# A change to a kernel

A Trainium2 kernel in Tile. Each change is traced through the code before it is run; then its result is given, and at the end why.

## The inputs

From the reference program:

~~~python
D_MODEL = 1024
BATCH = 1
SEQ = 512
DEPTH = 1
D_FF = 2816
PLE_DIM = 256
HG_HEADS = 4
HG_KDIM = 128
HG_VDIM = 128
HG_FDIM = HG_HEADS * HG_KDIM
HG_WIDTH = HG_HEADS * HG_VDIM
CHUNK = 64
MLA_HEADS = 4
Q_LORA = 256
KV_LORA = 128
NOPE_DIM = 128
ROPE_DIM = 64
V_DIM = 128
QK_DIM = NOPE_DIM + ROPE_DIM
MLA_WIDTH = MLA_HEADS * V_DIM
QBLOCK = 128
ROPE_THETA = 10000.0
MIX_WIDTH = HG_WIDTH + MLA_WIDTH
IN_SIZES = (HG_FDIM, HG_FDIM, HG_WIDTH, HG_WIDTH, Q_LORA, KV_LORA, ROPE_DIM)
IN_WIDTH = sum(IN_SIZES)
EPS = 1e-6
kernel_name = "hymba_hgrn2_mla_macaron_ple"
_drawn_inputs = setup_inputs
def setup_inputs(seed: int = 0) -> dict:
    key = jax.random.key(seed)
    ks = jax.random.split(key, 24)
    def w(k, shape, fan_in):
        return jax.random.normal(k, shape, jnp.float32) * fan_in ** -0.5
    def gain(k, shape):
        return 1.0 + 0.02 * jax.random.normal(k, shape, jnp.float32)
    offsets = jax.random.randint(ks[2], (BATCH, 1), 0, 1024, dtype=jnp.int32)
    positions = offsets + jnp.arange(SEQ, dtype=jnp.int32)[None, :]
    return {
        "x": jax.random.normal(ks[0], (BATCH, SEQ, D_MODEL), jnp.float32),
        "p": jax.random.normal(ks[1], (DEPTH, BATCH, SEQ, PLE_DIM), jnp.float32),
        "positions": positions,
        "ln_ffn1": gain(ks[3], (DEPTH, D_MODEL)),
        "w1_gate": w(ks[4], (DEPTH, D_MODEL, D_FF), D_MODEL),
        "w1_up": w(ks[5], (DEPTH, D_MODEL, D_FF), D_MODEL),
        "w1_down": w(ks[6], (DEPTH, D_FF, D_MODEL), D_FF),
        "ln_mix": gain(ks[7], (DEPTH, D_MODEL)),
        "w_in": w(ks[8], (DEPTH, D_MODEL, IN_WIDTH), D_MODEL),
        "hg_lb_logits": 0.5 * jax.random.normal(ks[9], (DEPTH + 1, HG_FDIM), jnp.float32),
        "hg_out_norm": gain(ks[10], (DEPTH, HG_HEADS, HG_VDIM)),
        "q_a_norm": gain(ks[11], (DEPTH, Q_LORA)),
        "w_q_up": w(ks[12], (DEPTH, Q_LORA, MLA_HEADS * QK_DIM), Q_LORA),
        "kv_a_norm": gain(ks[13], (DEPTH, KV_LORA)),
        "w_kv_up": w(ks[14], (DEPTH, KV_LORA, MLA_HEADS * (NOPE_DIM + V_DIM)), KV_LORA),
        "w_out": w(ks[15], (DEPTH, MIX_WIDTH, D_MODEL), MIX_WIDTH),
        "ln_ffn2": gain(ks[16], (DEPTH, D_MODEL)),
        "w2_gate": w(ks[17], (DEPTH, D_MODEL, D_FF), D_MODEL),
        "w2_up": w(ks[18], (DEPTH, D_MODEL, D_FF), D_MODEL),
        "w2_down": w(ks[19], (DEPTH, D_FF, D_MODEL), D_FF),
        "ln_ple": gain(ks[20], (DEPTH, D_MODEL)),
        "w_ple_gate": w(ks[21], (DEPTH, D_MODEL, D_MODEL), D_MODEL),
        "w_ple_proj": w(ks[22], (DEPTH, PLE_DIM, D_MODEL), PLE_DIM),
        "ln_final": gain(ks[23], (D_MODEL,)),
    }
def setup_inputs(seed=0):
    import zlib
    import numpy as np
    out = dict(_drawn_inputs(seed))
    spreads = {}
    factors = {'ln_ffn1': 6.205,
     'ln_mix': 3.751,
     'hg_out_norm': 23.882,
     'q_a_norm': 8.0,
     'kv_a_norm': 8.0,
     'ln_ffn2': 21.571,
     'ln_ple': 200.0,
     'ln_final': 24.603,
     'w_ple_gate': 30.568,
     'p': 8.0,
     'w_ple_proj': 8.0}
    for name, (base, spread) in spreads.items():
        noise = np.random.default_rng([zlib.crc32(name.encode()), seed]).standard_normal(out[name].shape)
        drawn = base * np.exp(spread * noise) if base else spread * noise
        out[name] = __import__('jax').numpy.asarray(drawn.astype(out[name].dtype))
    for name, factor in factors.items():
        out[name] = (out[name] * factor).astype(out[name].dtype)
    return out
~~~

## The kernel

This version passes the check below.

~~~python
from contextlib import ExitStack
import numpy as np
import concourse.bass as bass
import concourse.tile as tile
from concourse import mybir
from concourse._compat import with_exitstack
from concourse.masks import make_identity
F32 = mybir.dt.float32
F32R = mybir.dt.float32r
I32 = mybir.dt.int32
U8 = mybir.dt.uint8
AF = mybir.ActivationFunctionType
ALU = mybir.AluOpType
PSUM = bass.MemoryType.PSUM
P = 128
T = 512
D = 1024
KD = D // P
DFF = 2816
KF = DFF // P
H = 4
EPS = 1e-6
QK_SCALE = 192 ** -0.5
NEG = -1.0e30
CH = 8
RAW = 16
V_LN1, V_LNM, V_HGN, V_QAN, V_KVAN, V_LN2, V_LNP, V_LNF, V_LB, V_INVF, V_SGN = (
    0, 8, 16, 20, 22, 23, 31, 39, 47, 55, 56)
NVEC = 57
class WStream:
    def __init__(self, nc, pool, dram, loads):
        self.nc, self.pool, self.dram = nc, pool, dram
        self.loads = list(loads)
        self.raws, self.ready, self.left = [], [], []
        self.n_load = self.n_piece = 0
        self.ahead = 1
    def load(self):
        start, n = self.loads.pop(0)
        t = self.pool.tile([P, RAW * P], F32, tag="wraw", name=f"wraw{self.n_load}", bufs=3)
        self.n_load += 1
        src = self.dram[start * P * P:(start + n) * P * P].rearrange("(p c) -> p c", p=P)
        self.nc.sync.dma_start(t[:, :n * P], src)
        self.raws += [(t, o, min(CH, n - o)) for o in range(0, n, CH)]
    def _piece(self):
        if not self.raws:
            self.load()
        raw, o, n = self.raws.pop(0)
        c = self.n_piece
        self.n_piece += 1
        hi = self.pool.tile([P, CH * P], F32R, tag="whi", name=f"whi{c}", bufs=3)
        lo = self.pool.tile([P, CH * P], F32R, tag="wlo", name=f"wlo{c}", bufs=3)
        self._split(raw, o, n, hi, lo)
        self.ready.append([(hi, lo, o, n) for o in range(n)])
    def _split(self, raw, o, n, hi, lo):
        src = raw[:, o * P:(o + n) * P]
        self.nc.scalar.activation(hi[:, :n * P], src, AF.Copy)
        self.nc.vector.tensor_tensor(lo[:, :n * P], src, hi[:, :n * P].bitcast(F32), op=ALU.subtract)
    def keep(self, new):
        if not self.raws:
            self.load()
        raw, o, n = self.raws.pop(0)
        n_now = CH // 2
        if n > n_now:
            self.raws.insert(0, (raw, o + n_now, n - n_now))
        hi, lo = new("kh", F32R), new("kl", F32R)
        self._split(raw, o, n_now, hi, lo)
        return [(hi[:, i * P:(i + 1) * P], lo[:, i * P:(i + 1) * P]) for i in range(n_now)]
    def next(self, n=1):
        if not self.left:
            while len(self.ready) < self.ahead and (self.raws or self.loads):
                self._piece()
            self.left = self.ready.pop(0)
        hi, lo, o, end = self.left[0]
        assert o + n <= end
        self.left = self.left[n:]
        s = slice(o * P, (o + n) * P)
        return hi[:, s], lo[:, s]
@with_exitstack
def block_kernel(ctx: ExitStack, tc: tile.TileContext, xT, pT, pos, wst, loads, vecs, cmask, tmask, outT):
    nc = tc.nc
    V, S, G, PE = nc.vector, nc.scalar, nc.gpsimd, nc.tensor
    const = ctx.enter_context(tc.tile_pool(name="const", bufs=1))
    wpool = ctx.enter_context(tc.tile_pool(name="w", bufs=1))
    slots = ctx.enter_context(tc.tile_pool(name="slots", bufs=1))
    tmp = ctx.enter_context(tc.tile_pool(name="tmp", bufs=1))
    ps = ctx.enter_context(tc.tile_pool(name="ps", bufs=1, space=PSUM))
    W = WStream(nc, wpool, wst, loads)
    count = [0]
    def nm(s):
        count[0] += 1
        return f"{s}_{count[0]}"
    def slot(name, dt=F32):
        return slots.tile([P, T], dt, tag="slot", name=nm(name), bufs=NSLOT)
    def tmpt(name, tag="tmp", bufs=4):
        return tmp.tile([P, T], F32, tag=tag, name=nm(name), bufs=bufs)
    def acc(name):
        return ps.tile([P, T], F32, tag="acc", name=nm(name), bufs=3)
    def tps(name):
        return ps.tile([P, T], F32, tag="t", name=nm(name), bufs=3)
    def aslot(name, dt=F32):
        return slots.tile([P, T], dt, tag="a", name=nm(name), bufs=8)
    def aux(name):
        return ps.tile([P, T], F32, tag="aux", name=nm(name), bufs=2)
    vec = const.tile([P, NVEC], F32, name="vec")
    h = [const.tile([P, T], F32, tag=f"h{k}", name=f"h{k}") for k in range(KD)]
    nc.sync.dma_start(vec, vecs)
    for k in range(KD):
        nc.sync.dma_start(h[k], xT[k * P:(k + 1) * P, :])
        if k in (0, 1, 2):
            W.load()
    ones = const.tile([P, 1], F32, name="ones")
    V.memset(ones, 1.0)
    ones_r = const.tile([P, P], F32R, name="ones_r")
    V.tensor_copy(ones_r, ones.broadcast_to([P, P]))
    warm = const.tile([P, 1], F32, name="warm")
    S.activation(warm, ones, AF.Silu)
    ident = const.tile([P, P], F32, name="ident")
    make_identity(nc, ident)
    cm = const.tile([P, P], F32, name="cm")
    nc.gpsimd.dma_start(cm, cmask)
    tm = const.tile([P, 5, 64], U8, name="tm")
    def vcol(c):
        return vec[:, c:c + 1]
    def mm3(out, a, b, start, stop):
        PE.matmul(out, a[0], b[0], start=start, stop=False)
        PE.matmul(out, a[0], b[1], start=False, stop=False)
        PE.matmul(out, a[1], b[0], start=False, stop=stop)
    def split(src, hi, lo, g=None):
        if g is None:
            S.activation(hi, src, AF.Copy)
            V.tensor_tensor(lo, src, hi.bitcast(F32), op=ALU.subtract)
        else:
            S.activation(hi, src, AF.Copy, scale=g)
            V.scalar_tensor_tensor(lo, src, g, hi.bitcast(F32), op0=ALU.mult, op1=ALU.subtract)
    def rsqrt_of(ss, n, width):
        v = tmp.tile([P, 16], F32, tag="rv", name=nm("rv"), bufs=2)[:, :n]
        V.tensor_scalar(v, ss, 1.0 / width, EPS, op0=ALU.mult, op1=ALU.add)
        y = tmp.tile([P, 16], F32, tag="ry", name=nm("ry"), bufs=2)[:, :n]
        yi = y.bitcast(I32)
        V.tensor_scalar(yi, v.bitcast(I32), 1, None, op0=ALU.logical_shift_right)
        V.tensor_scalar(yi, yi, -1.0, float(0x5F3759DF), op0=ALU.mult, op1=ALU.add)
        u = tmp.tile([P, 16], F32, tag="ru", name=nm("ru"), bufs=2)[:, :n]
        for _ in range(3):
            V.scalar_tensor_tensor(u, y, -0.5, y, op0=ALU.mult, op1=ALU.mult)
            V.tensor_tensor(u, u, v, op=ALU.mult)
            V.scalar_tensor_tensor(y, u, 1.5, y, op0=ALU.add, op1=ALU.mult)
        return y
    def col_sums(sqs, out):
        for j in range(sqs[0].shape[1] // P):
            for i, sq in enumerate(sqs):
                PE.matmul(out[:, j:j + 1], sq[:, j * P:(j + 1) * P], ones,
                          start=(i == 0), stop=(i == len(sqs) - 1))
    def broadcast_ps(r):
        n = r.shape[1]
        parts = tmp.tile([P, 8], F32R, tag="rp", name=nm("rp"), bufs=2)[:, :2 * n]
        V.tensor_copy(parts[:, :n], r)
        V.tensor_tensor(parts[:, n:], r, parts[:, :n].bitcast(F32), op=ALU.subtract)
        b = aux("rbp")
        for i in range(2):
            dg = tmp.tile([P, T], F32R, tag="tmp", name=nm("dg"), bufs=4)[:, :n * P]
            V.tensor_tensor(dg.rearrange("p (j t) -> p j t", j=n),
                            ident.unsqueeze(1).broadcast_to([P, n, P]),
                            parts[:, i * n:(i + 1) * n].bitcast(F32).unsqueeze(2).broadcast_to([P, n, P]), op=ALU.mult)
            PE.matmul(b[:, :n * P], ones_r, dg, start=(i == 0), stop=(i == 1))
        return b
    class Norm:
        def __init__(self, gcol):
            self.gcol, self.hi, self.lo, self.sum = gcol, [], [], None
        def add(self, k, square=True):
            hi = tmp.tile([P, T], F32R, tag=f"xh{k}", name=nm("xh"), bufs=1)
            lo = tmp.tile([P, T], F32R, tag=f"xl{k}", name=nm("xl"), bufs=1)
            split(h[k], hi, lo, vcol(self.gcol + k))
            self.hi.append(hi)
            self.lo.append(lo)
            if square:
                self.square(k)
        def square(self, k):
            if self.sum is None:
                self.sum = tmpt("ssum", tag="ssum", bufs=1)
                S.activation(self.sum, h[k], AF.Square)
            else:
                sq = tmpt("sq", tag="sq", bufs=2)
                S.activation(sq, h[k], AF.Square)
                V.tensor_tensor(self.sum, self.sum, sq, op=ALU.add)
        def finish(self):
            ss = aux("ss")
            col_sums([self.sum], ss)
            return rsqrt_of(ss[:, :4], 4, D)
        def x(self, k):
            return self.hi[k], self.lo[k]
    def row_bcast(r, tag):
        b = broadcast_ps(r)
        o = tmpt("rb", tag=tag, bufs=1) if tag == "rb" else slot(tag)
        S.activation(o, b, AF.Copy)
        return o
    def ffn(norm, next_norm, first=(), extra=None):
        a_hi, a_lo = [], []
        rb = None
        first = list(first)
        def product(new):
            if first:
                return first.pop(0)
            u = new("gu")
            for k in range(KD):
                mm3(u, W.next(), norm.x(k), k == 0, k == KD - 1)
            return u
        for f in range(KF):
            g = product(acc)
            u = product(tps)
            if rb is None:
                rb = row_bcast(norm.finish(), "rb")
            gs = tmpt("gs")
            V.tensor_tensor(gs, g, rb, op=ALU.mult)
            S.activation(gs, gs, AF.Silu)
            if f == KF - 1:
                S.activation(warm, gs[:, 0:1], AF.Sigmoid)
            a = tmpt("a")
            V.tensor_tensor(a, u, gs, op=ALU.mult)
            new = aslot if f < 4 else slot
            hi, lo = new("ah", F32R), new("al", F32R)
            split(a, hi, lo)
            a_hi.append(hi)
            a_lo.append(lo)
            if extra and f == 3:
                extra()
        for m in range(KD):
            d = acc("down")
            for f in range(KF):
                mm3(d, W.next(), (a_hi[f], a_lo[f]), f == 0, f == KF - 1)
            t = tmpt("dt")
            V.scalar_tensor_tensor(t, d, 0.5, rb, op0=ALU.mult, op1=ALU.mult)
            V.tensor_tensor(h[m], h[m], t, op=ALU.add)
            next_norm.add(m)
    tables = {}
    def make_tables():
        posi = tmpt("posi").bitcast(I32)
        nc.gpsimd.dma_start(posi, pos.partition_broadcast(P) if pos.ndim == 1 else pos.broadcast_to([P, T]))
        ang = tmpt("ang", tag="ssum", bufs=1)
        V.tensor_copy(ang, posi)
        V.tensor_scalar(ang, ang, vcol(V_INVF), None, op0=ALU.mult)
        C1 = 6.28125
        C2 = float(np.float32(2 * np.pi - C1))
        C2 = float(np.float32(np.round(C2 * 2 ** 21) / 2 ** 21))
        C3 = float(np.float32(2 * np.pi - C1 - C2))
        MAGIC = 12582912.0
        def sine(shift, name):
            kq = tmpt("kq")
            V.tensor_scalar(kq, ang, float(np.float32(1 / (2 * np.pi))), shift / 4.0, op0=ALU.mult, op1=ALU.add)
            V.tensor_scalar(kq, kq, MAGIC, None, op0=ALU.add)
            V.tensor_scalar(kq, kq, MAGIC, None, op0=ALU.subtract)
            r = tmpt("kr")
            V.scalar_tensor_tensor(r, kq, -C1, ang, op0=ALU.mult, op1=ALU.add)
            V.scalar_tensor_tensor(r, kq, -C2, r, op0=ALU.mult, op1=ALU.add)
            V.scalar_tensor_tensor(r, kq, -C3, r, op0=ALU.mult, op1=ALU.add)
            if shift:
                V.tensor_scalar(r, r, float(np.pi / 2), None, op0=ALU.add)
            V.tensor_scalar(r, r, 3.1415925, -3.1415925, op0=ALU.min, op1=ALU.max)
            o = const.tile([P, T], F32, tag=name, name=name)
            S.activation(o, r, AF.Sin)
            return o
        cos = sine(1, "cos")
        sin = sine(0, "sin")
        V.tensor_scalar(sin, sin, vcol(V_SGN), None, op0=ALU.mult)
        tmi = tmpt("tmi").bitcast(I32)[:, :5 * 64].rearrange("p (l t) -> p l t", l=5)
        nc.gpsimd.dma_start(tmi, tmask)
        V.tensor_copy(tm, tmi)
        lb = const.tile([P, H], F32, name="lb")
        oml = const.tile([P, H], F32, name="oml")
        l0, l1 = vec[:, V_LB:V_LB + H], vec[:, V_LB + H:V_LB + 2 * H]
        mx = const.tile([P, H], F32, name="lbm")
        e0 = const.tile([P, H], F32, name="lbe0")
        e1 = const.tile([P, H], F32, name="lbe1")
        V.tensor_tensor(mx, l0, l1, op=ALU.max)
        V.tensor_tensor(e0, l0, mx, op=ALU.subtract)
        V.tensor_tensor(e1, l1, mx, op=ALU.subtract)
        S.activation(e0, e0, AF.Exp)
        S.activation(e1, e1, AF.Exp)
        V.tensor_tensor(mx, e0, e1, op=ALU.add)
        V.reciprocal(mx, mx)
        V.tensor_tensor(lb, e0, mx, op=ALU.mult)
        V.tensor_scalar(oml, lb, -1.0, 1.0, op0=ALU.mult, op1=ALU.add)
        tables.update(cos=cos, sin=sin, lb=lb, oml=oml)
    n1 = Norm(V_LN1)
    first = [acc("gu"), tps("gu"), acc("gu")]
    for k in range(KD):
        n1.add(k, square=False)
        for u in first:
            mm3(u, W.next(), n1.x(k), k == 0, k == KD - 1)
    W.ahead = 3
    for k in range(KD):
        n1.square(k)
    nmix = Norm(V_LNM)
    ffn(n1, nmix, first, make_tables)
    cos, sin, lb, oml = (tables[n] for n in ("cos", "sin", "lb", "oml"))
    def project(name, out, n=2):
        u = acc(name)
        for k in range(KD):
            mm3(u, W.next(), nmix.x(k), k == 0, k == KD - 1)
            if k % n == n - 1:
                yield
        out(u)
    fs, ks, qs = [None] * H, [None] * H, [None] * H
    gg, xc, sqc = [], [], []
    rb = rc = None
    def out_f(hd):
        def out(u):
            nonlocal rb, rc
            if rb is None:
                rc = nmix.finish()
                rb = row_bcast(rc, "rb")
            t = tmpt("ft")
            V.tensor_tensor(t, u, rb, op=ALU.mult)
            f, kk = slot("f"), slot("k")
            S.activation(f, t, AF.Sigmoid)
            S.activation(kk, t, AF.Sigmoid, scale=-1.0)
            V.tensor_scalar(f, f, oml[:, hd:hd + 1], lb[:, hd:hd + 1], op0=ALU.mult, op1=ALU.add)
            V.tensor_scalar(kk, kk, oml[:, hd:hd + 1], None, op0=ALU.mult)
            fs[hd], ks[hd] = f, kk
        return out
    def out_q(hd):
        def out(u):
            qs[hd] = slot("q")
            V.tensor_tensor(qs[hd], u, rb, op=ALU.mult)
        return out
    def out_g(u):
        t = tmpt("gt")
        V.tensor_tensor(t, u, rb, op=ALU.mult)
        g = slot("gg")
        S.activation(g, t, AF.Silu)
        gg.append(g)
    def out_cq(u):
        c = tmpt("cqs")
        V.tensor_tensor(c, u, rb, op=ALU.mult)
        hi, lo = slot("ch", F32R), slot("cl", F32R)
        split(c, hi, lo, vcol(V_QAN + len(xc)))
        xc.append((hi, lo))
        sq = slot("cqq")
        S.activation(sq, c, AF.Square)
        sqc.append(sq)
    kvs = {}
    def out_ckv(u):
        c = tmpt("ckvs")
        V.tensor_tensor(c, u, rb, op=ALU.mult)
        hi, lo = slot("kvh", F32R), slot("kvl", F32R)
        split(c, hi, lo, vcol(V_KVAN))
        kvs["x"] = hi, lo
        kvs["sq"] = slot("ckvq")
        S.activation(kvs["sq"], c, AF.Square)
    def rope(u, r, out):
        a, b = tmpt("rpa"), tmpt("rpb")
        V.tensor_tensor(a, u, r, op=ALU.mult)
        for s in range(4):
            d = s ^ 1
            nc.sync.dma_start(b[d * 32:(d + 1) * 32, :], a[s * 32:(s + 1) * 32, :])
        V.tensor_tensor(out, a, cos, op=ALU.mult)
        V.tensor_tensor(b, b, sin, op=ALU.mult)
        V.tensor_tensor(out, out, b, op=ALU.add)
    def out_kr(u):
        kvs["rope"] = slot("krope")
        rope(u, rb, kvs["rope"])
    def chain(*gens):
        for g in gens:
            yield from g
    ad, ao1, ao2 = [None] * H, [None] * H, [None] * H
    tot, tots = [None] * H, [None] * H
    pairs = [None, None]
    def level0(hd):
        ad[hd] = aslot("ad")
        tot[hd] = fs[hd]
        tots[hd] = slot("tots")
        u = tps("s0")
        for c in range(4):
            cs = slice(c * P, (c + 1) * P)
            PE.matmul(u[:, cs], ks[hd][:, cs], qs[hd][:, cs], start=True, stop=True)
        V.tensor_tensor(qs[hd], qs[hd], fs[hd], op=ALU.mult)
        V.tensor_tensor(ad[hd].rearrange("p (c t) -> p c t", c=4), u.rearrange("p (c t) -> p c t", c=4),
                        ident.unsqueeze(1).broadcast_to([P, 4, P]), op=ALU.mult)
    def update(hd, m):
        q4 = qs[hd].rearrange("p (b two m) -> p b two m", two=2, m=m)
        k4 = ks[hd].rearrange("p (b two m) -> p b two m", two=2, m=m)
        t3 = tot[hd].rearrange("p (b two) -> p b two", two=2)
        nb = T // (2 * m)
        V.tensor_tensor(q4[:, :, 1, :], q4[:, :, 1, :], t3[:, :, 0:1].broadcast_to([P, nb, m]), op=ALU.mult)
        V.tensor_tensor(k4[:, :, 0, :], k4[:, :, 0, :], t3[:, :, 1:2].broadcast_to([P, nb, m]), op=ALU.mult)
        if nb > 1:
            nt = tots[hd][:, T - 2 * nb:T - nb]
            V.tensor_tensor(nt, t3[:, :, 0], t3[:, :, 1], op=ALU.mult)
            tot[hd] = nt
    def level(hd, lv):
        m = 1 << lv
        u = tps("sl")
        q4 = qs[hd].rearrange("p (c b two m) -> p c b two m", c=4, two=2, m=m)
        for c in range(4):
            if lv < 5:
                PE.matmul(u[:, c * 64:(c + 1) * 64], ks[hd][:, c * P:(c + 1) * P], q4[:, c, :, 1, :],
                          start=True, stop=True)
            else:
                for b in range(64 // m):
                    s = b * 2 * m
                    PE.matmul(u[s:s + m, c * 64 + b * m:c * 64 + (b + 1) * m], ks[hd][:, c * P + s:c * P + s + m],
                              q4[:, c, b, 1, :], start=True, stop=True)
        update(hd, m)
        if lv < 5:
            a5 = ad[hd].rearrange("p (c b two m) -> p c b two m", c=4, two=2, m=m)
            mask = tm[:, lv, :].rearrange("p (b m) -> p b m", m=m).unsqueeze(1)
            V.copy_predicated(a5[:, :, :, 1, :], mask.broadcast_to([P, 4, 64 // m, m]),
                              u[:, :256].rearrange("p (c b m) -> p c b m", c=4, m=m))
        else:
            a5 = ad[hd].rearrange("p (c b two m) -> p c b two m", c=4, two=2, m=m)
            u4 = u[:, :256].rearrange("p (c b m) -> p c b m", c=4, m=m)
            for b in range(64 // m):
                rows = slice(b * 2 * m, b * 2 * m + m)
                S.activation(a5[rows, :, b, 1, :], u4[rows, :, b, :], AF.Copy)
    def level128(hd):
        u = tps("sb")
        PE.matmul(u[:, 0:P], ks[hd][:, 0:P], qs[hd][:, P:2 * P], start=True, stop=True)
        PE.matmul(u[:, P:2 * P], ks[hd][:, 2 * P:3 * P], qs[hd][:, 3 * P:4 * P], start=True, stop=True)
        update(hd, P)
        if pairs[hd // 2] is None:
            pairs[hd // 2] = slot("ao1")
        ao1[hd] = pairs[hd // 2][:, (hd % 2) * 256:(hd % 2) * 256 + 256]
        S.activation(ao1[hd], u[:, :256], AF.Copy)
    def level256(hd):
        u = tps("sc")
        PE.matmul(u[:, 0:256], ks[hd][:, 0:P], qs[hd][:, 256:512], start=True, stop=True)
        PE.matmul(u[:, 256:512], ks[hd][:, P:2 * P], qs[hd][:, 256:512], start=True, stop=True)
        ao2[hd] = aslot("ao2")
        S.activation(ao2[hd], u, AF.Copy)
    def tree(heads):
        for step in [level0] + [lambda hd, lv=lv: level(hd, lv) for lv in range(7)] + [level128, level256]:
            for hd in heads:
                step(hd)
                yield
    def weave(main, n_main, side, n_side):
        done = 0
        for i, _ in enumerate(main):
            while done * n_main < (i + 1) * n_side and next(side, StopIteration) is not StopIteration:
                done += 1
        for _ in side:
            pass
    def proj_fq(*heads):
        return chain(*(project("ufq", mk(hd)) for hd in heads for mk in (out_f, out_q)))
    for _ in proj_fq(0, 1):
        pass
    weave(tree((0, 1)), 20, proj_fq(2, 3), FQ_STEPS)
    qn, qr, kn, vm = [], [], [], []
    def lora_norms():
        ssq = aux("ssq")
        col_sums(sqc, ssq)
        kvs["rbq"] = row_bcast(rsqrt_of(ssq[:, :4], 4, 256), "rbq")
        sskv = aux("sskv")
        col_sums([kvs["sq"]], sskv)
        kvs["r"] = rsqrt_of(sskv[:, :4], 4, 128)
        kvs["rbkv"] = row_bcast(kvs["r"], "rbkv")
        yield
    def up_projections():
        for hd in range(H):
            u = acc("qn")
            for j in range(2):
                mm3(u, W.next(), xc[j], j == 0, j == 1)
            t = slot("qn")
            V.tensor_tensor(t, u, kvs["rbq"], op=ALU.mult)
            qn.append(t)
            yield
        for pr in range(2):
            u = acc("qr")
            for j in range(2):
                mm3(u, W.next(), xc[j], j == 0, j == 1)
            t = slot("qr")
            rope(u, kvs["rbq"], t)
            qr.append(t)
            yield
        for hd in range(H):
            u = acc("kn")
            mm3(u, W.next(), kvs["x"], True, True)
            t = slot("kn")
            V.tensor_tensor(t, u, kvs["rbkv"], op=ALU.mult)
            kn.append(t)
            yield
        w = W.next(4)
        for j in range(4):
            u = acc("vm")
            ts = slice(j * P, (j + 1) * P)
            mm3(u, (kvs["x"][0][:, ts], kvs["x"][1][:, ts]), w, True, True)
            t = slot("vm")
            S.activation(t, u, AF.Copy, scale=kvs["r"][:, j:j + 1])
            vm.append(t)
            yield
    weave(tree((2, 3)), 20,
          chain(project("cq", out_cq), project("cq", out_cq), project("ckv", out_ckv), lora_norms(),
                project("kr", out_kr), *(project("ug", out_g) for _ in range(H)), up_projections()), UP_STEPS)
    krope = kvs["rope"]
    mla = []
    def attend(hd):
        pt = [slot("pt") for _ in range(4)]
        ro64 = slice((hd % 2) * 64, (hd % 2) * 64 + 64)
        for i in range(4):
            n = (i + 1) * P
            qs_ = slice(i * P, n)
            s = tps("sc")
            PE.matmul(s[:, :n], qn[hd][:, qs_], kn[hd][:, :n], start=True, stop=False)
            PE.matmul(s[:, :n], qr[hd // 2][ro64, qs_], krope[ro64, :n], start=False, stop=True)
            V.tensor_tensor(s[:, qs_], s[:, qs_], cm, op=ALU.add)
            mxr = tmp.tile([P, 1], F32, tag="mx", name=nm("mx"), bufs=4)
            V.reduce_max(mxr, s[:, :n], axis=mybir.AxisListType.X)
            V.tensor_scalar(mxr, mxr, -QK_SCALE, None, op0=ALU.mult)
            pr = slot("pr")
            sm = tmp.tile([P, 1], F32, tag="sm", name=nm("sm"), bufs=4)
            S.activation(pr[:, :n], s[:, :n], AF.Exp, bias=mxr, scale=QK_SCALE, accum_out=sm)
            V.reciprocal(sm, sm)
            V.tensor_scalar(pr[:, :n], pr[:, :n], sm, None, op0=ALU.mult)
            yield
            tp = aux("tp")
            for j in range(i + 1):
                PE.transpose(tp[:, j * P:(j + 1) * P], pr[:, j * P:(j + 1) * P], ident)
            for j in range(i + 1):
                if j % 2:
                    V.tensor_copy(pt[j][:, qs_], tp[:, j * P:(j + 1) * P])
                else:
                    S.activation(pt[j][:, qs_], tp[:, j * P:(j + 1) * P], AF.Copy)
            yield
        o = aux("om")
        for j in range(4):
            PE.matmul(o[:, j * P:], vm[j][:, hd * P:(hd + 1) * P], pt[j][:, j * P:], start=(j == 0), stop=(j == 3))
        hi, lo = slot("mh", F32R), slot("ml", F32R)
        S.activation(hi, o, AF.Copy)
        V.tensor_tensor(lo, o, hi.bitcast(F32), op=ALU.subtract)
        mla.append((hi, lo))
    vs, oh, hgrn = [], [], []
    def values():
        pv = [acc("uv") for _ in range(3)] + [tps("uv")]
        for k in range(KD):
            w_hi, w_lo = W.next(4)
            for j in range(4):
                ts = slice(j * P, (j + 1) * P)
                mm3(pv[j], (nmix.hi[k][:, ts], nmix.lo[k][:, ts]), (w_hi, w_lo), k == 0, k == KD - 1)
                if j % 2:
                    yield
        for j in range(4):
            v = slot("v")
            S.activation(v, pv[j], AF.Copy, scale=rc[:, j:j + 1])
            vs.append(v)
    def hgrn_out(heads):
        osq = aux("osq")
        for n, hd in enumerate(heads):
            o = acc("oh")
            hs = slice(hd * P, (hd + 1) * P)
            parts = [(c, slice(c * P, (c + 1) * P), ad[hd][:, c * P:(c + 1) * P]) for c in range(4)]
            parts += [(0, slice(P, 2 * P), ao1[hd][:, :P]), (2, slice(3 * P, 4 * P), ao1[hd][:, P:]),
                      (0, slice(2 * P, 4 * P), ao2[hd][:, :256]), (1, slice(2 * P, 4 * P), ao2[hd][:, 256:])]
            for i, (c, ts, a) in enumerate(parts):
                PE.matmul(o[:, ts], vs[c][:, hs], a, start=(i == 0), stop=(i == len(parts) - 1))
                if i % 4 == 3:
                    yield
            sq = tmpt("osq", tag="sq", bufs=2)
            S.activation(sq, o, AF.Square)
            oc = slot("oc")
            V.scalar_tensor_tensor(oc, o, vcol(V_HGN + hd), gg[hd], op0=ALU.mult, op1=ALU.mult)
            oh.append(oc)
            col_sums([sq], osq[:, n * 4:n * 4 + 4])
            yield
        ro = rsqrt_of(osq[:, :4 * len(heads)], 4 * len(heads), P)
        for n, hd in enumerate(heads):
            b = broadcast_ps(ro[:, n * 4:n * 4 + 4])
            V.tensor_tensor(oh[hd], oh[hd], b, op=ALU.mult)
            hi, lo = slot("mh", F32R), slot("ml", F32R)
            split(oh[hd], hi, lo)
            hgrn.append((hi, lo))
            yield
    weave(chain(*(attend(hd) for hd in range(H))), 32, chain(values(), hgrn_out((0, 1)), hgrn_out((2, 3))), HG_STEPS)
    mix = mla[:3] + hgrn + mla[3:]
    n2 = Norm(V_LN2)
    for m in range(KD):
        u = acc("wo")
        for k in range(KD):
            mm3(u, W.next(), mix[k], k == 0, k == KD - 1)
        V.tensor_tensor(h[m], h[m], u, op=ALU.add)
        n2.add(m)
    n3 = Norm(V_LNP)
    ffn(n2, n3)
    pp = []
    for j in range(2):
        praw = aslot("praw")
        nc.sync.dma_start(praw, pT[j * P:(j + 1) * P, :])
        hi, lo = aslot("ph", F32R), aslot("pl", F32R)
        split(praw, hi, lo)
        pp.append((hi, lo))
    wple = []
    W.ahead = 1
    def w_ple(i):
        while len(wple) <= i:
            wple.extend([W.next()] if len(wple) < 3 * CH else W.keep(slot))
        return wple[i]
    rb = None
    HT = T // 2
    for half in range(2):
        ts = slice(half * HT, (half + 1) * HT)
        total = None
        for m in range(KD):
            u = (acc, tps)[m % 2]("pg")
            for k in range(KD):
                x_hi, x_lo = n3.x(k)
                mm3(u[:, :HT], w_ple(m * 10 + k), (x_hi[:, ts], x_lo[:, ts]), k == 0, k == KD - 1)
            for j in range(2):
                mm3(u[:, HT:], w_ple(m * 10 + KD + j), (pp[j][0][:, ts], pp[j][1][:, ts]), j == 0, j == 1)
            if rb is None:
                rb = row_bcast(n3.finish(), "rb")
            t = tmpt("pgt")
            if total is None:
                total = aslot("total")
            else:
                sq = tmpt("sq", tag="sq", bufs=2)
            step = P if half and m == KD - 1 else HT
            for o in range(0, HT, step):
                c, hc = slice(o, o + step), h[m][:, half * HT + o:half * HT + o + step]
                V.tensor_tensor(t[:, c], u[:, c], rb[:, half * HT + o:half * HT + o + step], op=ALU.mult)
                S.activation(t[:, c], t[:, c], AF.Sigmoid)
                V.tensor_tensor(t[:, c], u[:, HT + o:HT + o + step], t[:, c], op=ALU.mult)
                V.tensor_tensor(hc, hc, t[:, c], op=ALU.add)
                if m == 0:
                    S.activation(total[:, c], hc, AF.Square)
                else:
                    S.activation(sq[:, c], hc, AF.Square)
                    V.tensor_tensor(total[:, c], total[:, c], sq[:, c], op=ALU.add)
        ss = aux("ss")
        col_sums([total[:, :HT]], ss)
        rf = broadcast_ps(rsqrt_of(ss[:, :2], 2, D))[:, :HT]
        for m, n in ((0, 2), (2, 2), (4, 2), (6, 1), (7, 1)):
            y = slot("y").rearrange("p (m t) -> p m t", m=2)
            for i in range(n):
                V.scalar_tensor_tensor(y[:, i, :], h[m + i][:, ts], vcol(V_LNF + m + i), rf, op0=ALU.mult, op1=ALU.mult)
            nc.sync.dma_start(outT[m * P:(m + n) * P, ts].rearrange("(m p) t -> p m t", p=P), y[:, :n, :])
NSLOT = 36
HG_STEPS = 28
UP_STEPS = 46
FQ_STEPS = 16
def _blocks(w1_gate, w1_up, w1_down, w_in, w_q_up, w_kv_up, w_out, w2_gate, w2_up, w2_down, w_ple_gate, w_ple_proj):
    out = []
    def tiles(w, cols):
        for k in range(w.shape[0] // P):
            out.append(w[k * P:(k + 1) * P, cols])
    def col(n):
        return slice(n, n + P)
    def ffn(g, u, d, first):
        parts = [(w, f) for f in range(KF) for w in (g, u)]
        for k in range(KD):
            for w, f in parts[:first]:
                out.append(w[k * P:(k + 1) * P, col(f * P)])
        for w, f in parts[first:]:
            tiles(w, col(f * P))
        for m in range(KD):
            tiles(d, col(m * P))
    ffn(w1_gate, w1_up, w1_down, 3)
    for hd in range(H):
        for base in (512, 0):
            tiles(w_in, col(base + hd * P))
    for c in (2048, 2048 + P, 2304):
        tiles(w_in, col(c))
    tiles(w_in, np.r_[2432:2496, 2432:2496])
    for hd in range(H):
        tiles(w_in, col(1536 + hd * P))
    for hd in range(H):
        tiles(w_q_up, col(hd * 192))
    for pr in range(2):
        a, b = 2 * pr * 192 + 128, (2 * pr + 1) * 192 + 128
        tiles(w_q_up, np.r_[a:a + 64, b:b + 64])
    for hd in range(H):
        tiles(w_kv_up, col(hd * 256))
    for hd in range(H):
        tiles(w_kv_up, col(hd * 256 + 128))
    for k in range(KD):
        for j in range(4):
            out.append(w_in[k * P:(k + 1) * P, col(1024 + j * P)])
    for m in range(KD):
        tiles(np.concatenate([w_out[4 * P:7 * P], w_out[:4 * P], w_out[7 * P:]]), col(m * P))
    ffn(w2_gate, w2_up, w2_down, 0)
    for m in range(KD):
        tiles(w_ple_gate, col(m * P))
        tiles(w_ple_proj, col(m * P))
    return out
def kernel(x, p, positions, ln_ffn1, w1_gate, w1_up, w1_down, ln_mix, w_in, hg_lb_logits, hg_out_norm,
           q_a_norm, w_q_up, kv_a_norm, w_kv_up, w_out, ln_ffn2, w2_gate, w2_up, w2_down, ln_ple,
           w_ple_gate, w_ple_proj, ln_final):
    import concourse.bacc as bacc
    from concourse.bass_utils import run_bass_kernel_spmd
    a = {k: np.asarray(v) for k, v in locals().items() if k not in ("bacc", "run_bass_kernel_spmd")}
    blocks = _blocks(a["w1_gate"][0], a["w1_up"][0], a["w1_down"][0], a["w_in"][0], a["w_q_up"][0],
                     a["w_kv_up"][0], a["w_out"][0], a["w2_gate"][0], a["w2_up"][0], a["w2_down"][0],
                     a["w_ple_gate"][0], a["w_ple_proj"][0])
    sizes = [3, 3, 6, 12, 8] + [16] * 31 + [16] * 8 + [12, 8] + [16] * 2 + [16] * 4 + [16] * 33 + [16] * 5
    starts = np.cumsum([0] + sizes).tolist()
    assert starts[-1] == len(blocks)
    loads = list(zip(starts, sizes))
    wst = np.concatenate([np.concatenate(blocks[i:i + n], axis=1).reshape(-1) for i, n in loads])
    def cols(v):
        return np.asarray(v, np.float32).reshape(-1, P).T
    half = 32
    invf = (np.float32(10000.0) ** (-np.arange(half, dtype=np.float32) / np.float32(half))).astype(np.float32)
    sgn = np.r_[-np.ones(half), np.ones(half)].astype(np.float32)
    vecs = np.concatenate([
        cols(a["ln_ffn1"][0]), cols(a["ln_mix"][0]), cols(a["hg_out_norm"][0]), cols(a["q_a_norm"][0]),
        cols(a["kv_a_norm"][0]), cols(a["ln_ffn2"][0]), cols(a["ln_ple"][0]), cols(a["ln_final"]),
        cols(a["hg_lb_logits"][0]), cols(a["hg_lb_logits"][1]),
        np.tile(invf, 4)[:, None], np.tile(sgn, 2)[:, None]], axis=1)
    vecs = np.ascontiguousarray(vecs)
    assert vecs.shape == (P, NVEC)
    i = np.arange(P)
    cmask = np.where(i[None, :] <= i[:, None], 0.0, NEG).astype(np.float32)
    tmask = np.zeros((P, 5, 64), np.int32)
    for lv in range(5):
        m = 1 << lv
        blk = np.arange(64) // m
        tmask[:, lv] = (i[:, None] // (2 * m) == blk[None, :]) & ((i[:, None] // m) % 2 == 0)
    arrays = {
        "xT": np.ascontiguousarray(a["x"][0].T), "pT": np.ascontiguousarray(a["p"][0, 0].T),
        "pos": np.ascontiguousarray(a["positions"]), "wst": wst, "vecs": vecs, "cmask": cmask,
        "tmask": tmask,
    }
    nc = bacc.Bacc("TRN2", target_bir_lowering=False, num_devices=1)
    ap = {n: nc.dram_tensor(n, v.shape, mybir.dt.from_np(v.dtype), kind="ExternalInput").ap() for n, v in arrays.items()}
    outT = nc.dram_tensor("outT", (D, T), F32, kind="ExternalOutput").ap()
    with tile.TileContext(nc) as tc:
        block_kernel(tc, ap["xT"], ap["pT"], ap["pos"], ap["wst"], loads, ap["vecs"], ap["cmask"], ap["tmask"], outT)
    r = run_bass_kernel_spmd(nc, [arrays], core_ids=[0])
    return np.ascontiguousarray(r.results[0]["outT"].T)[None]
~~~

## The check

Each version is built for the chip and then run in the instruction-level simulator with its race detector on. The run must end, and the outputs must be finite and agree with the reference within bounds. A version can fail by a data race, a semaphore race, a deadlock, NaN or inf, wrong values, a read of memory that it has not written, or a refusal by the build. The simulator fills memory that was never written with NaN and refuses most reads of bytes that still belong to an earlier tile. Tile gives a tile its slot at its first write; tiles of one tag take their slots in the order in which the code first writes them, while other ready work may be reordered; a deadlock over slots is found when the kernel is built.

## Change 1, to the kernel above

~~~diff
--- before.py
+++ after.py
@@ -519,7 +519,7 @@
                 else:
                     S.activation(pt[j][:, qs_], tp[:, j * P:(j + 1) * P], AF.Copy)
             yield
-        o = aux("om")
+        o = acc("om")
         for j in range(4):
             PE.matmul(o[:, j * P:], vm[j][:, hd * P:(hd + 1) * P], pt[j][:, j * P:], start=(j == 0), stop=(j == 3))
         hi, lo = slot("mh", F32R), slot("ml", F32R)
~~~

### Trace

1. The diff has one hunk, in `attend`. `o = aux("om")` becomes `o = acc("om")`. The tile moves from PSUM tag "aux" (bufs=2) to tag "acc" (bufs=3). Shape [P, T] F32, one bank, is unchanged, as are its four matmuls and the two readers that fill slots `mh` and `ml`.

2. Space and legality. The pool `ps` holds 3 acc + 3 t + 2 aux = 8 tiles of 2 KiB, all 8 banks, before and after, so the build has no space objection. Both tags give a [128, 512] F32 bank, so matmul output, ScalarE read and VectorE read stay legal. The accumulation group with `start=(j == 0)` still has its bank to itself. The PSUM rules close this.

3. Who else uses "acc" near `om`? The last weave runs `chain(*(attend(hd) ...))` against `chain(values(), hgrn_out(...), ...)`, with n_main 32 and `HG_STEPS = 28`. `values` takes `pv = [acc("uv") for _ in range(3)] + [tps("uv")]`, which is every acc slot plus one t slot. The acc users just before, `kn` and `vm`, belong to the previous weave and are drained by their own `slot` writes.

4. Where does `om` of head 0 fall in code order? `attend(0)` yields twice per i for four i, 8 yields in all. `om` is written on the ninth resume, that is, after main trips i=0..7.
   The side condition is `done * 32 < (i + 1) * 28`. Trip i=0: 0 < 28, one step, then 32 < 28 fails. Trip i=1: 32 < 56, done=2. Trip i=7: bound 224, 6*32=192 < 224 gives done=7, then 224 < 224 fails. So 7 side steps have been taken.

5. Where is `values` after 7 steps? It yields at j=1 and j=3 of each k, 16 yields over 8 k. Step 1 writes pv[0] and pv[1]; step 2 writes pv[2] and pv[3]; step 7 stops at k=3, j=1. All three acc tiles are open and have slots, because their first writes have been made. The readers `S.activation(v, pv[j], AF.Copy, scale=rc[:, j:j + 1])` come on the 17th resume, well after `om`.

6. Does `om` then merely wait? It is the fourth acc tile and needs the slot of pv[0], freed only after the copy of pv[0] into `v`. The remaining `values` matmuls for k=3..7 do not depend on `om`, so as ready work they could be placed ahead of it on TensorE. Being fourth is therefore not by itself a cycle; the question is whether the copy out can also overtake.

7. The copy out is the first write of `v = slot("v")`, tag "slot". In code order, `hi, lo = slot("mh", F32R), slot("ml", F32R)` are first written by `S.activation(hi, o, AF.Copy)` and the subtract right after `om`, on the ninth resume. The `v` tiles are written at the 17th side step, later. Tiles of one tag are first written in code order, so the first `v` must follow `mh`.

8. Following the dependencies: the `v` write waits for the `mh` write by tag order; `mh` reads `om`, so it waits for the `om` matmuls; `om` waits for a free acc slot; each acc slot is held by a pv tile; pv[0] is freed only by the `v` write. The circle is closed, and no other acc tile can be released to break it. Having NSLOT = 36 does not help, since the order, not the count, blocks `v`.

9. Was this closed before the change? With `aux("om")`, the two aux slots carried `tp` tiles, whose readers write `pt`, already begun or earlier in slot order. `values` touches no aux tile. So `om` got a bank without `values` finishing, `mh` went ahead, and `v` followed. The change removes exactly that separation.

10. Remaining heads. `attend(1)` reaches its `om` after main trip i=15: bound 16*28=448, done=14, still inside `values` (16 yields), so it would meet the same state. Later heads interleave with `oh = acc(...)` in `hgrn_out`, a lighter load. These come after the first stop.

11. Weighing: no race or stale read precedes this, since Tile still draws the dependencies on `om`. The cycle comes from code order and slot tags, so it is independent of timing. The forecast is a slot deadlock, found when the kernel is built, at the first `om`.

Verdict before the run: it deadlocks (chance of passing: 4 in 100).

### Result

The version deadlocked.

~~~text
DeadlockException: Deadlock detected!
Tile om_409_3800 (needed by I-3801, InstMatmult from kernel.py::524) is waiting for a slot of tag 'acc' of pool 'ps' (bufs=3); all of that tag's slots are held by uv_389_3684, uv_390_3685, uv_391_3686.
Tile sc_426_3875 (needed by I-3876, InstMatmult from kernel.py::501) is waiting for a slot of tag 't' of pool 'ps' (bufs=3); all of that tag's slots are held by sc_416_3813, sc_421_3846, uv_392_3687.
Tile wraw52_4524 (needed by I-4525, InstDMACopy from kernel.py::42) is waiting for a slot of tag 'wraw' of pool 'w' (bufs=3); all of that tag's slots are held by wraw49_4297, wraw50_4372, wraw51_4448.
Tile whi94_4335 (needed by I-4337, InstActivation from kernel.py::56) is waiting for a slot of tag 'whi' of pool 'w' (bufs=3); all of that tag's slots are held by whi91_3836, whi92_3900, whi93_4299.
If the tiles on a line above must be live at the same time, raise bufs= for their tag or give some of them another tag.
  line 722, in kernel: with tile.TileContext(nc) as tc:
~~~

## Trying a fix

Step 8 found it. The message's om_409_3800 is head 0's `om`; uv_389_3684, uv_390_3685 and uv_391_3686 are `pv[0]` to `pv[2]`, filling acc's bufs=3. A repair must leave one acc slot free; aux has the room that `om` left.

~~~diff
--- before.py
+++ after.py
@@ -529,5 +529,5 @@
     vs, oh, hgrn = [], [], []
     def values():
-        pv = [acc("uv") for _ in range(3)] + [tps("uv")]
+        pv = [acc("uv") for _ in range(2)] + [tps("uv"), aux("uv")]
         for k in range(KD):
             w_hi, w_lo = W.next(4)
~~~

Two acc slots stay with `pv`, so each `om` of heads 0 and 1 takes the third and its readers free it. The new risk is aux: `pv[3]` holds one of two slots until step 17, while the `tp` tiles pass through the other one by one. Later `osq` or `rbp` again leaves one for `tp`. `om` beside `oh` fits in acc. All 8 banks stay as before and the sums are unchanged, so a pass is likely. Chance of passing: 93 in 100.

The patched version passed the check.

The run confirms that putting `pv[2]` in the t slot that `pv[3]` had, and `pv[3]` in aux, cures the deadlock with `om` still in acc; it was not run on a chip. It does not show how the slots were shared. Given up is an overlap: while `values` is open, the `tp` tiles have one aux slot instead of two. By the code, a second `tps("uv")` could serve instead, leaving `sc` one t slot; no run tried it. The try says that a repair "must leave one acc slot free", which is too strict: `v` tiles of a tag other than "slot" would not wait for `mh`, and that would open the circle too; no run tried that either.

## Why change 1 failed

The rule that decides the case is stated with the check: tiles of one tag are first written in code order. It also binds the SBUF tag "slot", so a copy that would free a PSUM bank can wait on `mh`. Before the change, `om` took its bank from aux, which `values` did not hold, so head 0's `mh` did not wait for a `v`.

On a chip. The build stops while the instructions are being ordered, so no program exists and nothing reaches a chip.

The trace in hindsight. The forecast was right, and by the right cause. Steps 7 and 8 decided it, by following the copy out through the "slot" tag rather than stopping at three occupied banks.

Step 4 has one slip: for trip i=7 it says "6*32=192 < 224 gives done=7". That side step falls on trip i=6, where 192 < 196; on i=7 the test 224 < 224 fails at once. The total of 7 stands, and so does step 5.

Step 6 holds that the remaining `values` matmuls could be placed ahead of `om`. The `whi` line of the message bears it out: by the load sizes, pieces 0 to 90 end with the `values` weights, so `whi91` to `whi93` belong to `w_out`. Holding all three slots, they show that the `values` matmuls had been ordered.

Step 10's repeat at head 1 was not reached in the failing build. The patched version keeps `om` in acc for every head and leaves it a third slot while `values` is open.

To carry over. When a tile moves to another tag inside woven generators, check whether other live tiles, those of the other generator included, hold all of that tag's slots at its first write. Then check whether the instructions that would release them first write a tile of some tag that must come after this tile's own reader.
